# A change to a kernel

A Trainium2 kernel in raw Bass. Each change is traced through the code before it is run; then its result is given, and at the end why.

## The inputs

From the reference program:

~~~python
D_MODEL = 1024
BATCH = 1
SEQ = 1024
DEPTH = 2
CTX_LEN = 256
GRID_W = 64
ROPE_BASE = 10000.0
Q_BLOCK = 128
RMS_EPS = 1e-6
LN_EPS = 1e-5
A_WIDTH = 512
A_KERNEL = 31
B_HEADS = 4
B_HEAD_DIM = 64
B_V_DIM = 2 * B_HEAD_DIM
B_QK_COLS = B_HEADS * 2 * B_HEAD_DIM
B_WIDTH = B_HEADS * B_V_DIM
AB_IN = 2 * A_WIDTH + 2 * B_QK_COLS + B_WIDTH
AB_OUT = A_WIDTH + B_WIDTH
C_HEADS = 16
C_NOPE = 64
C_ROPE = 32
C_V = 64
C_Q_RANK = 768
C_KV_RANK = 256
C_IN = C_Q_RANK + C_KV_RANK + C_ROPE
FFN_HIDDEN = 2816
FFN_KERNEL = 3
N_EVEN = (DEPTH + 1) // 2
N_ODD = DEPTH // 2
kernel_name = 'hybrid_conv_diffattn_mla_dit_trunk'
_drawn_inputs = setup_inputs
def setup_inputs(seed: int = 0) -> dict:
    key = jax.random.key(seed)
    ks = iter(jax.random.split(key, 40))
    def nrm(shape, scale):
        return jax.random.normal(next(ks), shape, jnp.float32) * scale
    def gain(shape):
        return 1.0 + nrm(shape, 0.05)
    D = D_MODEL
    F = FFN_HIDDEN
    return {
        'x': nrm((BATCH, SEQ, D), 1.0),
        'c': nrm((BATCH, D), 1.0),
        'ctx': nrm((BATCH, CTX_LEN, D), 1.0),
        'c_ctx': nrm((D,), 1.0),
        'ada_w': nrm((DEPTH, D, 6 * D), 0.5 * D ** -0.5),
        'ada_b': nrm((DEPTH, 6 * D), 0.02),
        'norm_mix_pre': gain((DEPTH, D)),
        'norm_mix_post': gain((DEPTH, D)),
        'norm_ffn_pre': gain((DEPTH, D)),
        'norm_ffn_post': gain((DEPTH, D)),
        'ffn_w_up': nrm((DEPTH, D, 2 * F), D ** -0.5),
        'ffn_conv_w': nrm((DEPTH, FFN_KERNEL, F), FFN_KERNEL ** -0.5),
        'ffn_conv_b': nrm((DEPTH, F), 0.02),
        'ffn_w_down': nrm((DEPTH, F, D), F ** -0.5),
        'ab_w_in': nrm((N_EVEN, D, AB_IN), D ** -0.5),
        'a_conv_w': nrm((N_EVEN, A_KERNEL, A_WIDTH), A_KERNEL ** -0.5),
        'a_conv_b': nrm((N_EVEN, A_WIDTH), 0.02),
        'a_ln_g': gain((N_EVEN, A_WIDTH)),
        'a_ln_b': nrm((N_EVEN, A_WIDTH), 0.02),
        'b_lambda': nrm((N_EVEN, 4, B_HEAD_DIM), 0.1),
        'b_subln': gain((N_EVEN, B_V_DIM)),
        'ab_w_out': nrm((N_EVEN, AB_OUT, D), AB_OUT ** -0.5),
        'c_w_in': nrm((N_ODD, D, C_IN), D ** -0.5),
        'c_q_norm': gain((N_ODD, C_Q_RANK)),
        'c_kv_norm': gain((N_ODD, C_KV_RANK)),
        'c_w_uq': nrm((N_ODD, C_Q_RANK, C_HEADS * (C_NOPE + C_ROPE)), C_Q_RANK ** -0.5),
        'c_w_ukv': nrm((N_ODD, C_KV_RANK, C_HEADS * (C_NOPE + C_V)), C_KV_RANK ** -0.5),
        'c_w_out': nrm((N_ODD, C_HEADS * C_V, D), (C_HEADS * C_V) ** -0.5),
    }
def setup_inputs(seed=0):
    import zlib
    import numpy as np
    out = dict(_drawn_inputs(seed))
    spreads = {}
    factors = {'norm_mix_pre': 3.671,
     'norm_ffn_post': 2.856,
     'ffn_conv_b': 7.992,
     'a_conv_b': 7.653,
     'a_ln_g': 5.226,
     'a_ln_b': 8.0,
     'b_lambda': 7.274,
     'b_subln': 3.791,
     'c_q_norm': 8.0,
     'c_kv_norm': 3.805}
    for name, (base, spread) in spreads.items():
        noise = np.random.default_rng([zlib.crc32(name.encode()), seed]).standard_normal(out[name].shape)
        drawn = base * np.exp(spread * noise) if base else spread * noise
        out[name] = jnp.asarray(drawn.astype(out[name].dtype))
    for name, factor in factors.items():
        out[name] = (out[name] * factor).astype(out[name].dtype)
    return out
~~~

## The kernel

This version passes the check below. Parts that the changes do not touch are left out, as marked.

~~~python
import math
from collections import namedtuple
from contextlib import ExitStack, contextmanager
import numpy as np
import concourse.bass as bass
from concourse import mybir
F32 = mybir.dt.float32
F32R = mybir.dt.float32r
ALU = mybir.AluOpType
ACT = mybir.ActivationFunctionType
AX = mybir.AxisListType
P = 128
BANK = 512
BLOCK = 32
D = 1024
KD = D // P
# ... lines 17 to 25 left out
A_WIDTH = 512
A_KERNEL = 31
B_HEADS = 4
# ... lines 29 to 39 left out
MIX_SHIFT, MIX_SCALE, MIX_GATE, FFN_SHIFT, FFN_SCALE, FFN_GATE = range(6)
def token_chunks(tokens):
    return [(a, min(BANK, tokens - a)) for a in range(0, tokens, BANK)]
class Signal:
    def __init__(self, sem, ahead=0, step=1):
        self.sem, self.ahead, self.step = sem, ahead, step
    def nth(self, n):
        return n * self.step + (1 + self.ahead) * self.step
@contextmanager
def stage(nc, name, signals, ahead=(), inherited=()):
    ahead = dict(ahead)
    handles = [nc.alloc_semaphore(name=f"{name}_{n}") for n in signals]
# ... lines 52 to 63 left out
def row(ap_1d, n=P):
    return ap_1d.rearrange("(a n) -> a n", a=1).broadcast_to([n, ap_1d.shape[0]])
def column(ap_1d):
    return ap_1d.rearrange("(k p) -> p k", p=P)
class Modulation:
    SIGNALS = ["ada0_in", "ada1_in", "ada2_in", "bias0_in", "bias1_in", "bias_clear", "ada_read", "row_done",
               "row0_stored", "row1_stored"]
    TILES = 4
    def __init__(self, nc, ctx, name, s, silu, mod, ada_w, ada_b, first, groups, width, ks, ring, ps):
        def sb(label, shape):
            return ctx.enter_context(nc.sbuf_tensor(f"{name}_{label}", shape, F32))
        self.s, self.silu, self.mod, self.ada_w, self.ada_b = s, silu, mod, ada_w, ada_b
        self.first, self.groups, self.width, self.ks, self.ring = first, groups, width, ks, ring
        self.pieces = KD // ks
        self.columns = self.TILES * width
        self.w = sb("ada_w", [P, ring, ks, self.columns])
        self.bias = sb("ada_b", [P, 2, width])
        self.rows = sb("mod_rows", [P, 2, width])
        self.ps = ps
        self.ada_in, self.bias_in = (s.ada0_in, s.ada1_in, s.ada2_in), (s.bias0_in, s.bias1_in)
        self.stored = (s.row0_stored, s.row1_stored)
# ... lines 85 to 94 left out
        src = self.ada_w[layer].rearrange("(k p) n -> p k n", p=P)
# ... lines 96 to 133 left out
    def stores_over(self, eng):
        for j in range(min(2, self.groups)):
            eng.wait_ge(self.stored[j].sem, 32 * len(range(j, self.groups, 2)))
class TokenTail:
    SIGNALS = ["half_set", "rows_in", "gs_done", "x0_in", "x1_in", "x2_in", "square", "rstd_step", "rstd", "post_step", "x_new",
               "x0_stored", "x1_stored", "x2_stored", "pre_step", "h_done", "h_turned", "h_hi", "h_lo"]
    def __init__(self, nc, ctx, name, s, post, pre, kinds, turns, ident, home=None):
        def sb(label, shape, dt=F32):
            return ctx.enter_context(nc.sbuf_tensor(f"{name}_{label}", shape, dt))
        self.s, self.post, self.pre, self.kinds, self.ident = s, post, pre, kinds, ident
# ... lines 144 to 150 left out
        self.rows = sb("rows", [P, kinds * (3 if post and pre else 1 if post else 2), D])
# ... lines 152 to 191 left out
    def stores_over(self, sp):
        for j, stored in enumerate(self.x_stored):
            sp.wait_ge(stored.sem, 16 * len(range(j, self.turns, 3)))
# ... lines 195 to 288 left out
    def __init__(self, nc, ctx):
        self.q, self.k_hi, self.k_lo = (ctx.enter_context(nc.sbuf_tensor(f"da_first_{n}", [P, 2, T], F32R))
                                        for n in ("q", "k_hi", "k_lo"))
        self.lam = ctx.enter_context(nc.sbuf_tensor("da_lam", [P, 4, B_DIM], F32))
        self.loaded = nc.alloc_semaphore(name="first_head_in")
        self.conv_stored = nc.alloc_semaphore(name="last_conv_stored")
# ... lines 295 to 298 left out
    rows = B_HEADS * 2 * B_DIM
# ... lines 300 to 307 left out
    def __init__(self, nc, ctx, head):
        self.raw = ctx.enter_context(nc.sbuf_tensor("ab_raw", [P, 2, KD, P], F32))
        self.w_hi, self.w_lo = head.pieces(head.k_hi), head.pieces(head.k_lo)
        self.work = ctx.enter_context(nc.sbuf_tensor("ab_work", [P, KD * T], F32))
        self.cols = ctx.enter_context(nc.sbuf_tensor("ab_cols", [P, 2, KD, 2], F32))
        self.h = self.work[:, :].rearrange("p (k n) -> p k n", n=T)
    def shares(self, *shapes):
        a = 0
        for shape in shapes:
# ... lines 317 to 321 left out
    AT = A_WIDTH // P
# ... lines 323 to 329 left out
    ident = consts[0]
    PARTS = 2 * D // BANK
    SS, MS, RSTD = range(3)
    h, cols = inputs.h, inputs.cols
    with ExitStack() as ctx:
        def sb(label, shape, dt=F32):
            return ctx.enter_context(nc.sbuf_tensor(f"norm_{label}", shape, dt))
# ... lines 337 to 340 left out
        gain_col = sb("gain", [P, KD])
# ... lines 342 to 358 left out
        def tokens(t):
            return slice(t * P, (t + 1) * P)
# ... lines 361 to 485 left out
    AT = A_WIDTH // P
# ... lines 487 to 492 left out
        def sb(label, shape, dt=F32):
            return ctx.enter_context(nc.sbuf_tensor(f"ab_{label}", shape, dt))
        raw, w_hi, w_lo, h, cols = inputs.raw, inputs.w_hi, inputs.w_lo, inputs.h, inputs.cols
# ... lines 496 to 560 left out
            def weights(piece):
                if piece >= 2:
                    act.wait_ge(full[piece % 2].sem, NC * (piece // 2))
                hi(piece, w_hi[:, piece % 2, :, :])
# ... lines 565 to 655 left out
            def weights(piece):
                lo(piece, w_hi[:, piece % 2, :, :], w_lo[:, piece % 2, :, :])
# ... lines 658 to 845 left out
    handles = {n: nc.alloc_semaphore(name=f"{name}_{n}") for n in signals}
# ... lines 847 to 850 left out
    SIGNALS = ["next0_in", "next1_in", "next2_in", "next_hi", "next_ready"]
    RING = 3
    def __init__(self, w, hi, lo):
        self.w, self.hi, self.lo = w, hi, lo
        self.width = w.shape[1]
# ... lines 856 to 872 left out
    SIGNALS = ["first_in", "first_hi", "first_lo"]
    GATE = 1
    def __init__(self, w_up, hi, lo):
        self.w_up, self.hi, self.lo = w_up, hi, lo
    def load(self, sp, raw, signal):
        src = self.w_up.rearrange("(k p) (two f) -> p k two f", p=P, two=2)[:, :, self.GATE, 0:P]
# ... lines 879 to 886 left out
    def __init__(self, lower, upper):
        self.lower, self.upper = lower, upper
    def at(self, k):
        return self.lower[:, k, :] if k < KD // 2 else self.upper[:, k - KD // 2, :]
def ffn(nc, name, tokens, h_hi, h_lo, y_sum, w_up, conv_w, conv_b, w_down, first, residual=None, following=None, home=None):
# ... lines 892 to 902 left out
        def sb(label, shape, dt=F32):
            return ctx.enter_context(nc.sbuf_tensor(f"{name}_{label}", shape, dt))
# ... lines 905 to 1138 left out
QP = 2
class Fills:
    def __init__(self, groups):
        self.turned, self.product = [], []
        units, n = len(groups), 0
        for u in range(units + 1):
# ... lines 1145 to 1147 left out
            if u and u % QP == 0:
                self.product.append(n)
                n += 1
# ... lines 1151 to 1162 stand in the diff
    def groups(n):
        first = unit(n)[1]
        return [list(range(a, min(a + 4, KT))) for a in range(first, KT, 4)]
    ADA_GROUPS = (2 * 6 * D - ada_first) // D
# ... lines 1167 to 1187 left out
    with ExitStack() as ctx:
        def sb(label, shape, dt=F32):
            return ctx.enter_context(nc.sbuf_tensor(f"da_{label}", shape, dt))
        q_st = [head.q, sb("q_stacked", [P, 2, T], F32R)]
        k_hi = [head.k_hi, sb("k_hi", [P, 2, T], F32R)]
        k_lo = [head.k_lo, sb("k_lo", [P, 2, T], F32R)]
        v = sb("v", [P, 2, KT, P])
        e1 = sb("e1", [P, 3, T])
        e2 = sb("e2", [P, 2, T])
        pt = sb("pt", [P, 2, KT + 1, QP * P])
        o_t = sb("o", [P, 2, QP * P])
        lam_t = head.lam
        lam_prod = sb("lam_prod", [P, 2, B_DIM])
        lam_small = sb("lam_small", [P, 8])
        stats = sb("stats", [P, 4, 8])
        s_ps = ctx.enter_context(nc.psum_tensor("da_scores", [P, 2, 3 * BANK], F32))
        t_ps = ctx.enter_context(nc.psum_tensor("da_turned", [P, 2, BANK], F32))
        s = ctx.enter_context(stage(nc, "da", [
            "qk0_in", "qk1_in", "v0_in", "v1_in", "lam_step", "lam_exp", "lam_done",
            "s1_full", "s2_full", "max1", "max2", "exp1", "exp2", "inverse", "factor", "p_done",
            "t_full", "t_copied", "o_full", "o_out", "o0_stored", "o1_stored"] + Modulation.SIGNALS,
# ... lines 1209 to 1215 stand in the diff
        @block.sync
        def _(sp):
            def next_head(h):
# ... lines 1219 to 1221 left out
                load_heads(sp, qk, h, q_st[j], k_hi[j], k_lo[j], qk_in[j].sem)
# ... lines 1223 to 1241 left out
            values(3)
# ... lines 1243 to 1248 stand in the diff
            act.activation(lam_small[:, 2:4], lam_small[:, 0:2], ACT.Exp).then_inc(s.lam_exp.sem, 1)
            def exponentials(n):
                first = unit(n)[1] * P
                for half, e, mx, done in ((0, e1[:, n % 3, :], s.max1, s.exp1), (1, e2[:, n % 2, :], s.max2, s.exp2)):
                    act.wait_ge(mx.sem, n + 1)
                    if half == 0 and n >= 3:
                        act.wait_ge(s.t_full.sem, copies_before[n - 3])
# ... lines 1256 to 1260 left out
            def turn_copy(n):
                pair, cols = n // QP, slice(n % QP * P, (n % QP + 1) * P)
# ... lines 1263 to 1276 left out
        def _(dve):
# ... lines 1278 to 1314 left out
            for n in range(ALL + QP + 1):
# ... lines 1316 to 1321 left out
                if n and window(n - 1) is not None:
# ... lines 1323 to 1329 stand in the diff
                    .then_inc(o_stored[pair % 2].sem, 16)
# ... lines 1331 to 1338 stand in the diff
                u, first = unit(n)
                j = n // NU % 2
                full, exp = ((s.s1_full, s.exp1), (s.s2_full, s.exp2))[half]
                if n == 0 and half == 0:
                    pe.wait_ge(head.loaded, 16 * head.LOADS)
                elif n % NU == 0 and half == 0:
                    pe.wait_ge(qk_in[j].sem, 16 * head.LOADS * (n // NU // 2 + j))
# ... lines 1346 to 1358 left out
                    pe.wait_ge({"t_copied": s.t_copied, "o_out": s.o_out, "row_done": s.row_done}[sem].sem, value)
# ... lines 1360 to 1386 left out
            for n in range(ALL + QP):
                for at in range(3):
                    if n < ALL and at < len(groups(n)):
                        turned(n, at)
                    if n + 2 < ALL and at < 2:
                        scores(n + 2, at)
                if pair_at(n) is not None:
                    product(pair_at(n))
# ... lines 1395 to 1413 stand in the diff
        return 0 if t < XT else 1
# ... lines 1415 to 1429 stand in the diff
        ones = sb("ones", [P, P])
        minus_half = sb("minus_half", [P, NORMS])
        ps = ctx.enter_context(nc.psum_tensor("out0_ps", [P, 2, D], F32))
        turned_ps = ctx.enter_context(nc.psum_tensor("out0_turned", [P, 2, BANK], F32))
        sums_ps = ctx.enter_context(nc.psum_tensor("out0_sums", [P, BANK], F32))
# ... lines 1435 to 1447 stand in the diff
        def tokens(t):
            return slice(t * P, (t + 1) * P)
        def stat(at, part, t):
            return small[:, at + part, t:t + 1]
# ... lines 1452 to 1464 stand in the diff
                if t < 3:
                    sp.wait_ge(s.w_ready.sem, X + t + 1)
                else:
                    sp.wait_ge(x_stored[t % 3].sem, 16 * (t // 3))
                    sp.wait_ge(s.h_done.sem, t - 2)
                sp.dma_start(work[:, X + t % 3, :], x_old(t)).then_inc(x_in[t % 3].sem, 16)
# ... lines 1471 to 1498 stand in the diff
                inputs(t + 2)
                if t == N - 1:
                    sp.wait_ge(x_stored[(N - 3) % 3].sem, 16 * ((N - 3) // 3 + 1))
                    sp.wait_ge(s.h_done.sem, N - 2)
# ... lines 1503 to 1508 left out
        def _(pe):
            def mean(t):
# ... lines 1511 to 1517 stand in the diff
                mm.then_inc(s.mean_full.sem, 1)
            def sums(t):
# ... lines 1520 to 1525 stand in the diff
                    mm = pe.matmul(stat_ps[:, B_HEADS:NORMS], sq[:, k, :], ones[:, 0:1], start=k == 0, stop=k == AT - 1)
                mm.then_inc(s.stat_full.sem, 1)
            def spread(t):
# ... lines 1529 to 1534 stand in the diff
                mm.then_inc(s.spread.sem, 1)
            def step(t, k, half):
                cols_ = slice(half * BANK, (half + 1) * BANK)
                return exact_product(pe, ps[:, t % 2, cols_], y_hi[:, k, tokens(t)], y_lo[:, k, tokens(t)],
                                     w_hi.at(k)[:, cols_], w_lo.at(k)[:, cols_], k == 0, k == KD - 1)
            def turn(t):
                pe.wait_ge(s.h_done.sem, t + 1)
                if t:
                    pe.wait_ge(s.f_done.sem, t)
                for k in range(KD):
                    mm = pe.transpose(turned_ps[:, k // 4, k % 4 * P:(k % 4 + 1) * P], work[:, H, k * P:(k + 1) * P],
# ... lines 1546 to 1555 stand in the diff
                if t >= N:
                    continue
# ... lines 1558 to 1560 left out
                if t == 0:
                    for k in range(KD):
# ... lines 1563 to 1571 stand in the diff
                    continue
                for k in range(KD):
# ... lines 1574 to 1583 left out
        def _(act):
            def weights(k):
                act.wait_ge(w_in[k].sem, 16)
                act.activation(w_hi.at(k), work[:, k, :], ACT.Copy).then_inc(s.w_hi_done.sem, 1)
            def square_heads(t):
                if t >= N:
                    return
                act.wait_ge(uo_in[t % 2].sem, 32 * (t // 2 + 1))
                if t:
                    act.wait_ge(s.stat_full.sem, t)
                act.activation(sq[:, AT:KD, :], uo[:, t % 2, AT:KD, :], ACT.Square).then_inc(s.squared.sem, 1)
            def square_line(t):
                if t >= N:
                    return
                act.wait_ge(s.centred.sem, t + 1)
                act.activation(sq[:, 0:AT, :], uo[:, t % 2, 0:AT, :], ACT.Square).then_inc(s.squared.sem, 1)
# ... lines 1600 to 1610 stand in the diff
                if t >= 2:
                    act.wait_ge(s.x_done.sem, t - 1)
# ... lines 1613 to 1628 left out
            def modulated(t):
# ... lines 1630 to 1635 left out
                for k in range(part):
                    ins = act.activation(work[:, F, k * P:(k + 1) * P], turned_ps[:, k // 4, k % 4 * P:(k % 4 + 1) * P],
                                         ACT.Identity, scale=cols[:, kind(t), 0, k:k + 1],
                                         bias=cols[:, kind(t), 1, k:k + 1])
                ins.then_inc(s.f_done.sem, 1)
# ... lines 1641 to 1657 stand in the diff
                square_heads(t + LEAD)
                finish(t + 1)
                square_line(t + LEAD)
# ... lines 1661 to 1667 left out
        def _(dve):
            def weights(k):
                dve.wait_ge(s.w_hi_done.sem, k + 1)
                dve.tensor_tensor(w_lo.at(k), work[:, k, :], w_hi.at(k).bitcast(F32), ALU.subtract)\
                   .then_inc(s.w_ready.sem, 1)
            def spread_over(ap):
                return ap.rearrange("p (a n) -> p a n", a=1).broadcast_to([P, AT, P])
            def centre(t):
                if t >= N:
                    return
                dve.wait_ge(s.mean_full.sem, t + 1)
                part = uo[:, t % 2, 0:AT, :]
                dve.scalar_tensor_tensor(out=part, in0=spread_over(mean_ps), scalar=-1.0 / A_WIDTH, in1=part,
                                         op0=ALU.mult, op1=ALU.add).then_inc(s.centred.sem, 1)
            def mean_squares(t):
                if t >= N:
                    return
                dve.wait_ge(s.stat_full.sem, t + 1)
                dve.tensor_scalar(ms[:, t, 0:B_HEADS], stat_ps[:, 0:B_HEADS], 1.0 / P, RMS_EPS, ALU.mult, ALU.add)
                dve.tensor_scalar(ms[:, t, B_HEADS:NORMS], stat_ps[:, B_HEADS:NORMS], 1.0 / A_WIDTH, LN_EPS,
                                  ALU.mult, ALU.add).then_inc(s.ms_done.sem, 1)
            def normalise(t):
# ... lines 1690 to 1693 left out
                dve.tensor_tensor(line, line, spread_over(line_ps), ALU.mult).then_inc(s.normed.sem, 1)
                dve.scalar_tensor_tensor(out=heads, in0=heads, scalar=gains[:, 2 * AT:],
                                         in1=head_ps[:, :].rearrange("p (k n) -> p k n", n=P), op0=ALU.mult,
                                         op1=ALU.mult).then_inc(s.normed.sem, 1)
            def split(t):
                if t >= N:
                    return
                dve.wait_ge(s.y_hi_done.sem, t + 1)
# ... lines 1702 to 1714 stand in the diff
                    dve.tensor_tensor(g, g, work[:, JUNK, :], ALU.mult).then_inc(s.gates_done.sem, 1)
                dve.wait_ge(s.gates_done.sem, 2)
# ... lines 1717 to 1734 left out
            def last_half(t):
# ... lines 1736 to 1738 left out
                for k in range(half, KD):
                    dve.tensor_scalar(work[:, F, k * P:(k + 1) * P], turned_ps[:, k // 4, k % 4 * P:(k % 4 + 1) * P],
                                      cols[:, kind(t), 0, k:k + 1], cols[:, kind(t), 1, k:k + 1], ALU.mult, ALU.add)\
                       .then_inc(s.last_f.sem, 1)
                dve.wait_ge(s.last_f.sem, half)
                f = work[:, F, half * P:KD * P].rearrange("p (k n) -> p k n", n=P)
                hi = y_hi[:, half:KD, tokens(t)]
                dve.tensor_copy(hi, f).then_inc(s.last_hi.sem, 1)
# ... lines 1747 to 1767 stand in the diff
                if t == N:
# ... lines 1769 to 1808 left out
def project_out(nc, name, y_hi, y_lo, tokens, weights, post, pre, x_old, x_new, ident, first):
    N = tokens // P
    with ExitStack() as ctx:
        w_hi, w_lo = weights.hi, weights.lo
        y = weights.raw
        ps = ctx.enter_context(nc.psum_tensor(f"{name}_ps", [P, 2, D], F32))
# ... lines 1815 to 1832 left out
        def _(pe):
            for t in range(N + 2):
                if t < N:
# ... lines 1836 to 1838 left out
                    if t == 0:
                        for k in range(KD):
                            pe.wait_ge(s.w_ready.sem, k + 1)
                            for half in range(2):
                                cols = slice(half * BANK, (half + 1) * BANK)
# ... lines 1844 to 1898 left out
def project_latents(nc, y_sum, post, pre, x_old, x_new, w_hi, w_lo, q_gain, kv_gain, cq, ckv, k_pe, ident):
    N = TT
    SPLITS = ((0, 0, BANK), (1, BANK, C_Q_RANK - BANK), (2, C_Q_RANK, C_IN - C_Q_RANK))
    LATENTS = C_Q_RANK + C_KV_RANK
    LT = LATENTS // P
    QT = C_Q_RANK // P
    gate_rows, post_gain = post
    scale_rows, shift_rows, pre_gain = pre
# ... lines 1907 to 1921 left out
    with ExitStack() as ctx:
        def sb(label, shape, dt=F32):
            return ctx.enter_context(nc.sbuf_tensor(f"lat_{label}", shape, dt))
# ... lines 1925 to 1928 left out
        post_row = sb("post_gain", [P, D])
        gates = sb("gates", [P, 2, D])
        cols = sb("cols", [P, 2, 2, KD])
        gain_col = sb("gain_col", [P, KD])
        small = sb("small", [P, 6, N])
        h_hi = sb("h_hi", [P, 2, KD, P], F32R)
        h_lo = sb("h_lo", [P, 2, KD, P], F32R)
        p_t = sb("p", [P, 2, C_IN])
        out_t = sb("out", [P, 2, LT + 1, P])
        gains = sb("gains", [P, LATENTS])
# ... lines 1939 to 1941 left out
        ps = ctx.enter_context(nc.psum_tensor("lat_ps", [P, 3, BANK], F32))
# ... lines 1943 to 2181 left out
    for dst, src in ((k[0], k_parts[0]), (q[0], q_parts[0]), (q[1], q_parts[1]), (k[1], k_parts[1])):
        sp.dma_start(dst[0:C_NOPE, :].bitcast(F32), src[h * C_NOPE:(h + 1) * C_NOPE, :]).then_inc(signal, 16)
    first = C_HEADS * C_NOPE + h * C_ROPE
    for dst, src in zip(q, q_parts):
        sp.dma_start(dst[C_NOPE:C_NOPE + C_ROPE, :].bitcast(F32), src[first:first + C_ROPE, :]).then_inc(signal, 16)
def load_positions(sp, k, k_parts, signal):
    for dst, src in zip(k, k_parts):
# ... lines 2189 to 2204 left out
    N = len(items)
# ... lines 2206 to 2213 left out
        def sb(label, shape, dt=F32):
            return ctx.enter_context(nc.sbuf_tensor(f"up_{label}", shape, dt))
# ... lines 2216 to 2232 left out
        x_in, w_in = (s.x0_in, s.x1_in), (s.w0_in, s.w1_in)
# ... lines 2234 to 2252 left out
        def tile_of(kind, j):
            return 3 * j if kind == "pe" else j // 2 * 3 + 1 + j % 2
# ... lines 2255 to 2261 left out
            def weights(m):
                if m >= 2:
                    sp.wait_ge(s.w_split.sem, m - 1)
                if m < GROUPS:
                    sp.dma_start(w_raw[:, m % 2, 0:KK * KV_W].rearrange("p (k n) -> p k n", k=KK),
                                 w_ukv.rearrange("(k p) n -> p k n", p=P)[:, :, m * KV_W:(m + 1) * KV_W])\
                      .then_inc(w_in[m % 2].sem, 16)
                else:
                    g = m - GROUPS
                    sp.dma_start(w_raw[:, m % 2, :].rearrange("p (k n) -> p k n", k=CK),
                                 w_uq.rearrange("(k p) n -> p k n", p=P)[:, :, g * Q_W:(g + 1) * Q_W])\
                      .then_inc(w_in[m % 2].sem, 16)
# ... lines 2274 to 2516 left out
def latent_attention(nc, y_hi, y_lo, q_parts, k_parts, v_rows, ident, w_raw, w_out, q_first, k_first, first_in,
# ... lines 2518 to 2521 left out
    PAIRS = UNITS // 2
# ... lines 2523 to 2525 left out
    FILLS = 7
# ... lines 2527 to 2540 left out
    with ExitStack() as ctx:
        def sb(label, shape, dt=F32):
            return ctx.enter_context(nc.sbuf_tensor(f"mla_{label}", shape, dt))
# ... lines 2544 to 2550 left out
        o_t = sb("o", [P, 2, 2, P])
        neg_max = sb("neg_max", [P, UNITS])
        sums = sb("sums", [P, UNITS])
# ... lines 2554 to 2744 left out
        def _(pool):
            def spread(p):
                pool.wait_ge(s.inverted.sem, p + 1)
                if p >= 2:
                    pool.wait_ge(s.t_full.sem, fills(fill(2 * p - 3, 2)))
                pool.tensor_copy(inv_rows[:, p % 2, :].rearrange("p (a b) -> p a b", b=C_V),
                                 inv[:, 2 * p:2 * p + 2].rearrange("p (a b) -> p a b", b=1)
                                 .broadcast_to([P, 2, C_V])).then_inc(s.inv_spread.sem, 1)
# ... lines 2753 to 2771 left out
def trunk(nc, i, consts, ropes, out):
    def scratch(label, *shape):
        return nc.dram_tensor(f"scratch_{label}", list(shape), F32, kind="Internal").ap()
    mod = scratch("mod", 2, 2 * 6 * D)
    conv_out = scratch("conv", A_WIDTH, T)
    qk = [scratch(f"qk_{part}", 4 * B_HEADS * B_DIM, T) for part in ("hi", "lo")]
    v_rows = scratch("v", T, A_WIDTH)
    def mods(layer, part, kinds=2):
        first = (layer * 6 + part) * D
        return [mod[r, first:first + D] for r in range(kinds)]
    x = i.x[0]
    ctx_rows = i.ctx[0]
    with ExitStack() as ctx:
        def sb(label, shape, dt=F32):
            return ctx.enter_context(nc.sbuf_tensor(label, shape, dt))
        ident, turn_a, turn_c = (sb(n, [P, P]) for n in ("ident", "turn_a", "turn_c"))
        silu = sb("silu", [P, KD, BLOCK])
        heads = ExitStack()
        head = FirstHead(nc, heads)
        with ExitStack() as layer0:
            inputs = FirstInputs(nc, layer0, head)
            first_norm(nc, inputs, silu, (ident, turn_a, turn_c), consts, i.c[0], i.c_ctx, i.ada_w[0, :, 0:2 * D],
                       i.ada_b[0, 0:2 * D], i.norm_mix_pre[0], x, ctx_rows, i.ab_w_in[0])
            h_hi = layer0.enter_context(nc.sbuf_tensor("h_hi0", [P, KD, T], F32R))
            h_lo = layer0.enter_context(nc.sbuf_tensor("h_lo0", [P, KD, T], F32R))
# ... lines 2797 to 2803 stand in the diff
        x1, x2, x3 = (scratch(n, T, D) for n in ("x1", "x2", "x3"))
        def tile_of(rows):
            return lambda t: rows[t * P:(t + 1) * P, :]
        with ExitStack() as layer0:
            y_hi = layer0.enter_context(nc.sbuf_tensor("y_hi0", [P, KD, T], F32R))
            y_lo = layer0.enter_context(nc.sbuf_tensor("y_lo0", [P, KD, T], F32R))
# ... lines 2810 to 2818 stand in the diff
                ring.close()
                cq, ckv, k_pe = scratch("cq", C_Q_RANK, SEQ), scratch("ckv", C_KV_RANK, T), scratch("k_pe", C_ROPE, T)
                project_latents(nc, y_sum, (mods(0, FFN_GATE), i.norm_ffn_post[0]),
# ... lines 2822 to 2826 left out
        with ExitStack() as layer1:
            first_head = ExitStack()
            q_first, k_first = ([first_head.enter_context(nc.sbuf_tensor(f"{name}_first_{part}", [C_NOPE + C_ROPE, n],
                                                                     F32R, side="right")) for part in ("hi", "lo")]
                                for name, n in (("q", SEQ), ("k", T)))
            first_in, last_stored = (nc.alloc_semaphore(name=n) for n in ("first_in", "last_stored"))
            project_heads(nc, q_parts, k_parts, mla_v, cq, ckv, k_pe, i.c_w_uq[0], i.c_w_ukv[0], ropes[2], ropes[3],
                          turn_c, q_first, k_first, first_in, last_stored)
            y_hi = layer1.enter_context(nc.sbuf_tensor("y_hi1", [P, KD, SEQ], F32R))
            y_lo = layer1.enter_context(nc.sbuf_tensor("y_lo1", [P, KD, SEQ], F32R))
# ... lines 2837 to 2840 left out
            first = FirstWeights(i.ffn_w_up[1], *(layer1.enter_context(nc.sbuf_tensor(f"ring1_{n}", [P, 4, D], F32R))
# ... lines 2842 to 2847 left out
            with nc.sbuf_tensor("y_sum1", [P, XT, D], F32, side="right") as y_sum:
# ... lines 2849 to 2882 left out
~~~

## The check

Each version is built for the chip and then run in the instruction-level simulator with its race detector on. The run must end, and the outputs must be finite and agree with the reference within bounds. A version can fail by a data race, a semaphore race, a deadlock, NaN or inf, wrong values, a read of memory that it has not written, or a refusal by the build. The simulator fills memory that was never written with NaN and refuses most reads of bytes that still belong to an earlier tile. The race detector takes semaphore waits and drains, with what follows from them, as order. Queue order serves between TensorE's matmuls and transposes, except in the row-tile case below; on another engine it does not order a compute instruction's write after an earlier compute instruction's read, whatever the distance. It also counts as data races, when nothing orders them, two engines on one PSUM bank and 32-partition quadrant, reads included; two matmuls from different row tiles of one tiling mode into one bank and quadrant; and two Pool instructions in which different Q7 cores both read or both write the same 16 partitions, the cores being counted from each operand's start partition. A wait on an engine's compute instruction covers its earlier compute instructions. Most reads of SBUF or PSUM bytes last written under another tensor's name are refused, padding included.

## Change 1, to the kernel above

~~~diff
--- before.py
+++ after.py
@@ -1151,12 +1151,14 @@
         self.count = n
         self.turns_before = [sum(len(g) for g in groups[:u]) for u in range(units)]
         self.turns = n - len(self.product)
-def diff_attention(nc, head, o_heads, qk, v_rows, ident, silu, mod, ada_w, ada_b, ada_first):
+def diff_attention(nc, head, joined, o_heads, qk, v_rows, ident, silu, mod, ada_w, ada_b, ada_first):
     KT = T // P
     UNITS = [(u, 0) for u in range(XT)] + [(u, XT) for u in range(XT, TT)]
     NU = len(UNITS)
     ALL = B_HEADS * NU
     PAIRS = NU // QP
+    POOL_PAIRS = ALL // QP - 2
+    FIRST_PAIR = (B_HEADS - 1) * PAIRS
     chunks = token_chunks(T)
     def unit(n):
         return UNITS[n % NU]
@@ -1209,7 +1211,7 @@
             inherited=(head.loaded, head.conv_stored)))
         qk_in, v_in = [s.qk0_in, s.qk1_in], [s.v0_in, s.v1_in]
         o_stored = [s.o0_stored, s.o1_stored]
-        m = Modulation(nc, ctx, "da", s, silu, mod, ada_w, ada_b, ada_first, ADA_GROUPS, D // 4, KD, 2,
+        m = Modulation(nc, ctx, "da", s, silu, mod, ada_w, ada_b, ada_first, ADA_GROUPS, D // 4, KD, 1,
                        lambda g: t_ps[:, ada_fill[g] % 2, 0:D // 4])
         block = ctx.enter_context(nc.Block())
         NEG_MAX, SUMS, INVERSE, FACTOR = 0, 2, 4, 6
@@ -1243,6 +1245,25 @@
             m.load(sp, 7)
             m.load(sp, 8)
             m.load(sp, 9)
+            for k in range(KD):
+                joined.load_weights(sp, k)
+            sp.wait_ge(s.row0_stored.sem, 64)
+            sp.wait_ge(s.row1_stored.sem, 32)
+            joined.load_rows(sp)
+            sp.wait_ge(o_stored[FIRST_PAIR % 2].sem, 16 * (FIRST_PAIR // 2 + 1))
+            joined.load_tokens(sp, 0)
+            joined.load_tokens(sp, 1)
+            for pair in range(POOL_PAIRS, ALL // QP):
+                h, at = pair // PAIRS, pair % PAIRS
+                sp.wait_ge(s.o_out.sem, pair + 1)
+                sp.dma_start(o_heads[h * P:(h + 1) * P, at * QP * P:(at + 1) * QP * P], o_t[:, pair % 2, :])\
+                  .then_inc(joined.signals.tail_stored.sem, 16)
+            g = ADA_GROUPS - 1
+            a = ada_first + g * m.columns
+            sp.wait_ge(s.row_done.sem, g + 1)
+            for r in range(2):
+                sp.dma_start(mod[r, a:a + m.columns].rearrange("(j n) -> j n", j=m.TILES), m.rows[r:P:BLOCK, g % 2, :])\
+                  .then_inc(joined.signals.tail_stored.sem, 16)
         @block.scalar
         def _(act):
             act.wait_ge(s.lam_step.sem, 2)
@@ -1323,7 +1344,7 @@
                     m.add(dve, window(n - 1))
         @block.gpsimd
         def _(pool):
-            for pair in range(ALL // QP):
+            for pair in range(POOL_PAIRS):
                 h, at = pair // PAIRS, pair % PAIRS
                 pool.wait_ge(s.o_out.sem, pair + 1)
                 pool.dma_start(o_heads[h * P:(h + 1) * P, at * QP * P:(at + 1) * QP * P], o_t[:, pair % 2, :])\
@@ -1331,8 +1352,8 @@
                 if pair % 2:
                     m.store(pool, pair // 2)
             for j in range(2):
-                pool.wait_ge(o_stored[j].sem, 16 * (ALL // QP // 2))
-            m.stores_over(pool)
+                pool.wait_ge(o_stored[j].sem, 16 * (POOL_PAIRS // 2))
+                pool.wait_ge(m.stored[j].sem, 32 * len(range(j, ADA_GROUPS - 1, 2)))
         @block.tensor
         def _(pe):
             def scores(n, half):
@@ -1395,19 +1416,58 @@
                 if window(n) is not None:
                     free(ada_fill[window(n)])
                     m.product(pe, window(n))
+class JoinInputs:
+    SIGNALS = ["uo0_in", "uo1_in", "small_in", "cols_in", "gates_in", "w0_in", "w1_in", "w2_in", "w3_in", "w4_in", "w5_in",
+               "w6_in", "w7_in", "tail_stored"]
+    def __init__(self, nc, ctx, conv_out, o_heads, ln_g, ln_b, subln, w_out, gate_rows, scale_rows, shift_rows, pre_gain):
+        def sb(label, shape):
+            return ctx.enter_context(nc.sbuf_tensor(f"out0_{label}", shape, F32, side="right"))
+        self.conv_out, self.o_heads, self.ln_g, self.ln_b, self.subln = conv_out, o_heads, ln_g, ln_b, subln
+        self.w_out, self.gate_rows, self.scale_rows, self.shift_rows = w_out, gate_rows, scale_rows, shift_rows
+        self.pre_gain = pre_gain
+        self.work = sb("work", [P, 8, D])
+        self.uo = sb("uo", [P, 2, KD, P])
+        self.gates = sb("gates", [P, 2, D])
+        self.cols = sb("cols", [P, 2, 2, KD])
+        self.gain_col = sb("gain_col", [P, KD])
+        self.gains = sb("gains", [P, 2 * (A_WIDTH // P) + 1])
+        self.handles = [nc.alloc_semaphore(name=f"out0_{n}") for n in self.SIGNALS]
+        self.signals = namedtuple("Signals", self.SIGNALS)(*(Signal(h, 0, 16) for h in self.handles))
+        self.uo_in = [self.signals.uo0_in, self.signals.uo1_in]
+        self.w_in = [self.signals.w0_in, self.signals.w1_in, self.signals.w2_in, self.signals.w3_in, self.signals.w4_in,
+                     self.signals.w5_in, self.signals.w6_in, self.signals.w7_in]
+    def load_tokens(self, sp, t):
+        AT = A_WIDTH // P
+        for src, a in ((self.conv_out, 0), (self.o_heads, AT)):
+            sp.dma_start(self.uo[:, t % 2, a:a + AT, :], src.rearrange("(k p) n -> p k n", p=P)[:, :, t * P:(t + 1) * P])\
+              .then_inc(self.uo_in[t % 2].sem, 16)
+    def load_weights(self, sp, k):
+        sp.dma_start(self.work[:, k, :], self.w_out[k * P:(k + 1) * P, :]).then_inc(self.w_in[k].sem, 16)
+    def load_rows(self, sp):
+        AT, s = A_WIDTH // P, self.signals
+        sp.dma_start(self.gains[:, 0:AT], column(self.ln_g), allow_slow_non_contiguous=True).then_inc(s.small_in.sem, 16)
+        sp.dma_start(self.gains[:, AT:2 * AT], column(self.ln_b), allow_slow_non_contiguous=True)\
+          .then_inc(s.small_in.sem, 16)
+        sp.dma_start(self.gains[:, 2 * AT:], column(self.subln)).then_inc(s.small_in.sem, 16)
+        for r in range(2):
+            sp.dma_start(self.cols[:, r, 0, :], column(self.scale_rows[r]), allow_slow_non_contiguous=True)\
+              .then_inc(s.cols_in.sem, 16)
+            sp.dma_start(self.cols[:, r, 1, :], column(self.shift_rows[r]), allow_slow_non_contiguous=True)\
+              .then_inc(s.cols_in.sem, 16)
+        sp.dma_start(self.gain_col[:, :], column(self.pre_gain), allow_slow_non_contiguous=True).then_inc(s.cols_in.sem, 16)
+        for r in range(2):
+            sp.dma_start(self.gates[:, r, :], row(self.gate_rows[r])).then_inc(s.gates_in.sem, 16)
 class OutWeights:
     def __init__(self, nc, ctx, name, raw, first):
         self.raw = raw
         self.hi, self.lo = (Halves(ctx.enter_context(nc.sbuf_tensor(f"{name}_w_{n}", [P, KD // 2, D], F32R)), upper)
                             for n, upper in (("hi", first.hi), ("lo", first.lo)))
-def join_project(nc, y_hi, y_lo, conv_out, o_heads, ln_g, ln_b, subln, w_out, post, pre, x_old, x_new, ident, first):
+def join_project(nc, joined, y_hi, y_lo, post_gain, x_old, x_new, ident, first):
     AT = A_WIDTH // P
     N = TT
     LEAD = 2
     NORMS = B_HEADS + 1
     X, H, F, JUNK = 2, 5, 6, 7
-    gate_rows, post_gain = post
-    scale_rows, shift_rows, pre_gain = pre
     SS, MS, RSTD = 0, 1, 2
     POST, PRE = 0, 3
     def kind(t):
@@ -1415,15 +1475,11 @@
     with ExitStack() as ctx:
         def sb(label, shape, dt=F32):
             return ctx.enter_context(nc.sbuf_tensor(f"out0_{label}", shape, dt))
-        work = sb("work", [P, 8, D])
+        work, uo, gates, cols, gain_col, gains = (joined.work, joined.uo, joined.gates, joined.cols, joined.gain_col,
+                                                  joined.gains)
         w_hi, w_lo = (Halves(sb(f"w_{n}", [P, KD // 2, D], F32R), upper)
                       for n, upper in (("hi", first.hi), ("lo", first.lo)))
-        uo = sb("uo", [P, 2, KD, P])
         sq = sb("sq", [P, KD, P])
-        gates = sb("gates", [P, 2, D])
-        cols = sb("cols", [P, 2, 2, KD])
-        gain_col = sb("gain_col", [P, KD])
-        gains = sb("gains", [P, 2 * AT + 1])
         ms = sb("ms", [P, N, NORMS])
         rstd = sb("rstd", [P, N, NORMS])
         small = sb("small", [P, 6, N])
@@ -1435,13 +1491,12 @@
         head_ps = ctx.enter_context(nc.psum_tensor("out0_heads", [P, BANK], F32))
         mean_ps, stat_ps, line_ps = sums_ps[:, 0:P], sums_ps[:, P:P + NORMS], sums_ps[:, 2 * P:3 * P]
         s = ctx.enter_context(stage(nc, "out0", [
-            "uo0_in", "uo1_in", "small_in", "w0_in", "w1_in", "w2_in", "w3_in", "w4_in", "w5_in", "w6_in", "w7_in", "cols_in", "gates_in", "gain_in", "x0_in", "x1_in", "x2_in",
+            "gain_in", "x0_in", "x1_in", "x2_in",
             "x0_stored", "x1_stored", "x2_stored", "set", "half_set", "w_hi_done", "w_ready", "cols_done", "gates_done",
             "mean_full", "centred", "squared", "stat_full", "ms_done", "rstd_done", "spread", "normed", "silu_done", "first_in", "first_hi", "first_lo",
             "y_hi_done", "y_ready", "y_full", "y_copied", "post_squared", "post_ms", "post_rstd", "post_step",
-            "x_done", "pre_squared", "pre_ms", "pre_rstd", "h_done", "h_turned", "f_done", "h_hi", "h_lo", "last_f", "last_hi"]))
-        uo_in = [s.uo0_in, s.uo1_in]
-        w_in = [s.w0_in, s.w1_in, s.w2_in, s.w3_in, s.w4_in, s.w5_in, s.w6_in, s.w7_in]
+            "x_done", "pre_squared", "pre_ms", "pre_rstd", "h_done", "h_turned", "f_done", "h_hi", "h_lo", "last_f", "last_hi"], inherited=joined.handles))
+        uo_in, w_in, loaded = joined.uo_in, joined.w_in, joined.signals
         x_in, x_stored = [s.x0_in, s.x1_in, s.x2_in], [s.x0_stored, s.x1_stored, s.x2_stored]
         block = ctx.enter_context(nc.Block())
         first_raw = work[:, X + (N - 3) % 3, :]
@@ -1452,13 +1507,9 @@
         @block.sync
         def _(sp):
             def inputs(t):
-                if t >= N:
-                    return
-                if t >= 2:
+                if t < N:
                     sp.wait_ge(s.y_ready.sem, t - 1)
-                for src, a in ((conv_out, 0), (o_heads, AT)):
-                    sp.dma_start(uo[:, t % 2, a:a + AT, :], src.rearrange("(k p) n -> p k n", p=P)[:, :, tokens(t)])\
-                      .then_inc(uo_in[t % 2].sem, 16)
+                    joined.load_tokens(sp, t)
             def load_x(t):
                 if t >= N:
                     return
@@ -1471,28 +1522,10 @@
             def store_x(t):
                 sp.wait_ge(s.x_done.sem, t + 1)
                 sp.dma_start(x_new(t), work[:, X + t % 3, :]).then_inc(x_stored[t % 3].sem, 16)
-            def weights(k):
-                sp.dma_start(work[:, k, :], w_out[k * P:(k + 1) * P, :]).then_inc(w_in[k].sem, 16)
-            inputs(0)
-            sp.dma_start(gains[:, 0:AT], column(ln_g), allow_slow_non_contiguous=True).then_inc(s.small_in.sem, 16)
-            sp.dma_start(gains[:, AT:2 * AT], column(ln_b), allow_slow_non_contiguous=True).then_inc(s.small_in.sem, 16)
-            sp.dma_start(gains[:, 2 * AT:], column(subln)).then_inc(s.small_in.sem, 16)
-            for k in range(2):
-                weights(k)
-            inputs(1)
-            for k in range(2, KD):
-                weights(k)
-            for r in range(2):
-                sp.dma_start(cols[:, r, 0, :], column(scale_rows[r]), allow_slow_non_contiguous=True)\
-                  .then_inc(s.cols_in.sem, 16)
-                sp.dma_start(cols[:, r, 1, :], column(shift_rows[r]), allow_slow_non_contiguous=True)\
-                  .then_inc(s.cols_in.sem, 16)
-            sp.dma_start(gain_col[:, :], column(pre_gain), allow_slow_non_contiguous=True).then_inc(s.cols_in.sem, 16)
-            inputs(2)
-            for r in range(2):
-                sp.dma_start(gates[:, r, :], row(gate_rows[r])).then_inc(s.gates_in.sem, 16)
+            sp.wait_ge(loaded.tail_stored.sem, 64)
             for t in range(3):
                 load_x(t)
+            inputs(2)
             sp.wait_ge(s.w_ready.sem, KD)
             sp.dma_start(work[:, JUNK, :], row(post_gain)).then_inc(s.gain_in.sem, 16)
             for t in range(1, N + 1):
@@ -1511,7 +1544,9 @@
                 if t >= N:
                     return
                 pe.wait_ge(uo_in[t % 2].sem, 32 * (t // 2 + 1))
-                if t:
+                if t == 1:
+                    pe.wait_ge(s.ms_done.sem, 1)
+                elif t:
                     pe.wait_ge(s.normed.sem, 2 * t)
                 for k in range(AT):
                     mm = pe.matmul(mean_ps, ones[:, :], uo[:, t % 2, k, :], start=k == 0, stop=k == AT - 1)
@@ -1520,6 +1555,8 @@
                 if t >= N:
                     return
                 pe.wait_ge(s.squared.sem, 2 * t + 2)
+                if t == 1:
+                    pe.wait_ge(s.normed.sem, 1)
                 for j in range(B_HEADS):
                     pe.matmul(stat_ps[:, j:j + 1], sq[:, AT + j, :], ones[:, 0:1], start=True, stop=True)
                 for k in range(AT):
@@ -1529,6 +1566,10 @@
                 if t >= N:
                     return
                 pe.wait_ge(s.rstd_done.sem, t + 1)
+                if t == 0:
+                    pe.wait_ge(s.centred.sem, 2)
+                elif t == 1:
+                    pe.wait_ge(s.normed.sem, 2)
                 pe.transpose(line_ps, rstd[:, t, B_HEADS:NORMS].broadcast_to([P, P]), ident[:, :])
                 for j in range(B_HEADS):
                     mm = pe.transpose(head_ps[:, j * P:(j + 1) * P], rstd[:, t, j:j + 1].broadcast_to([P, P]), ident[:, :])
@@ -1546,10 +1587,11 @@
                                       ident[:, :])
                 mm.then_inc(s.h_turned.sem, 1)
             pe.wait_ge(s.set.sem, 1)
-            for t in range(LEAD):
-                mean(t)
-                sums(t)
-                spread(t)
+            mean(0)
+            sums(0)
+            mean(1)
+            spread(0)
+            sums(1)
             for t in range(N + 2):
                 if t >= 2:
                     turn(t - 2)
@@ -1563,9 +1605,11 @@
                         pe.wait_ge(s.w_ready.sem, k + 1)
                         for half in range(2):
                             mm = step(t, k, half)
-                        if k == 2:
+                        if k == 0:
+                            spread(1)
+                        if k == 4:
                             mean(LEAD)
-                        if k == 5:
+                        if k == 6:
                             sums(LEAD)
                     mm.then_inc(s.y_full.sem, 1)
                     spread(LEAD)
@@ -1600,11 +1644,12 @@
             def finish(t):
                 if t >= N:
                     return
-                act.wait_ge(s.normed.sem, 2 * t + 2)
+                act.wait_ge(s.normed.sem, 2 * t + 1)
                 for k in range(AT):
                     act.activation(uo[:, t % 2, k, :], uo[:, t % 2, k, :], ACT.Silu, scale=gains[:, k:k + 1],
                                    bias=gains[:, AT + k:AT + k + 1]).then_inc(s.silu_done.sem, 1)
                 act.wait_ge(s.silu_done.sem, AT * (t + 1))
+                act.wait_ge(s.normed.sem, 2 * t + 2)
                 act.activation(y_hi[:, :, tokens(t)], uo[:, t % 2, :, :], ACT.Copy).then_inc(s.y_hi_done.sem, 1)
             def copy(t):
                 act.wait_ge(s.y_full.sem, t + 1)
@@ -1641,17 +1686,18 @@
                 act.wait_ge(s.f_done.sem, t + 1)
                 act.activation(y_hi[:, 0:part, tokens(t)], work[:, F, 0:part * P].rearrange("p (k n) -> p k n", n=P),
                                ACT.Copy).then_inc(s.h_hi.sem, 1)
-            act.wait_ge(s.small_in.sem, 48)
+            act.wait_ge(loaded.small_in.sem, 48)
             square_heads(0)
-            square_line(0)
             weights(0)
             weights(1)
+            square_line(0)
+            for k in range(2, 6):
+                weights(k)
+            square_heads(1)
+            square_line(1)
             finish(0)
-            square_heads(1)
-            weights(2)
-            square_line(1)
-            for k in range(3, KD):
-                weights(k)
+            weights(6)
+            weights(7)
             for t in range(N + 3):
                 if 1 <= t < N + 1:
                     copy(t - 1)
@@ -1702,13 +1748,13 @@
                 dve.tensor_tensor(y_lo[:, :, tokens(t)], uo[:, t % 2, :, :], y_hi[:, :, tokens(t)].bitcast(F32),
                                   ALU.subtract).then_inc(s.y_ready.sem, 1)
             def prepare():
-                dve.wait_ge(s.cols_in.sem, 80)
+                dve.wait_ge(loaded.cols_in.sem, 80)
                 for r in range(2):
                     c = cols[:, r, 0, :]
                     dve.tensor_scalar(c, c, 1.0, None, ALU.add).then_inc(s.cols_done.sem, 1)
                     dve.wait_ge(s.cols_done.sem, 2 * r + 1)
                     dve.tensor_tensor(c, c, gain_col[:, :], ALU.mult).then_inc(s.cols_done.sem, 1)
-                dve.wait_ge(s.gates_in.sem, 32)
+                dve.wait_ge(loaded.gates_in.sem, 32)
                 dve.wait_ge(s.gain_in.sem, 16)
                 for r in range(2):
                     g = gates[:, r, :]
@@ -1747,21 +1793,24 @@
                 dve.wait_ge(s.last_hi.sem, 1)
                 dve.tensor_tensor(y_lo[:, half:KD, tokens(t)], f, hi.bitcast(F32), ALU.subtract).then_inc(s.last_hi.sem, 1)
             dve.memset(ones[:, :], 1.0).then_inc(s.set.sem, 1)
-            dve.wait_ge(s.small_in.sem, 48)
+            dve.wait_ge(loaded.small_in.sem, 48)
             dve.tensor_scalar(gains[:, 2 * AT:], gains[:, 2 * AT:], 1.0 - LAMBDA_INIT, None, ALU.mult)\
                .then_inc(s.set.sem, 1)
             dve.wait_ge(s.set.sem, 2)
             centre(0)
-            mean_squares(0)
             weights(0)
             weights(1)
+            weights(2)
+            mean_squares(0)
+            weights(3)
+            centre(1)
+            weights(4)
             normalise(0)
+            weights(5)
             split(0)
-            centre(1)
-            weights(2)
             mean_squares(1)
-            for k in range(3, KD):
-                weights(k)
+            weights(6)
+            weights(7)
             for t in range(N + 3):
                 normalise(t + 1)
                 centre(t + LEAD)
@@ -2797,7 +2846,10 @@
             project_conv_diff(nc, inputs, head, i.b_lambda[0], h_hi, h_lo, conv_out, qk, v_rows, i.ab_w_in[0], i.a_conv_w[0], i.a_conv_b[0],
                               ropes[0], ropes[1], turn_a)
         o_heads = scratch("o_heads", A_WIDTH, T)
-        diff_attention(nc, head, o_heads, qk, v_rows, ident, silu, mod, i.ada_w, i.ada_b, 2 * D)
+        joining = ExitStack()
+        joined = JoinInputs(nc, joining, conv_out, o_heads, i.a_ln_g[0], i.a_ln_b[0], i.b_subln[0], i.ab_w_out[0],
+                            mods(0, MIX_GATE), mods(0, FFN_SCALE), mods(0, FFN_SHIFT), i.norm_ffn_pre[0])
+        diff_attention(nc, head, joined, o_heads, qk, v_rows, ident, silu, mod, i.ada_w, i.ada_b, 2 * D)
         heads.close()
         def old_rows(t):
             return x[t * P:(t + 1) * P, :] if t < XT else ctx_rows[(t - XT) * P:(t - XT + 1) * P, :]
@@ -2810,9 +2862,8 @@
             ring = ExitStack()
             first = FirstWeights(i.ffn_w_up[0], *(ring.enter_context(nc.sbuf_tensor(f"ring0_{n}", [P, 4, D], F32R))
                                                   for n in ("hi", "lo")))
-            join_project(nc, y_hi, y_lo, conv_out, o_heads, i.a_ln_g[0], i.a_ln_b[0], i.b_subln[0], i.ab_w_out[0],
-                         (mods(0, MIX_GATE), i.norm_mix_post[0]),
-                         (mods(0, FFN_SCALE), mods(0, FFN_SHIFT), i.norm_ffn_pre[0]), old_rows, tile_of(x1), ident, first)
+            join_project(nc, joined, y_hi, y_lo, i.norm_mix_post[0], old_rows, tile_of(x1), ident, first)
+            joining.close()
             with nc.sbuf_tensor("y_sum0", [P, TT, D], F32, side="right") as y_sum:
                 ffn(nc, "ffn0", T, y_hi, y_lo, y_sum, i.ffn_w_up[0], i.ffn_conv_w[0], i.ffn_conv_b[0],
                     i.ffn_w_down[0], first, following=NextWeights(i.c_w_in[0], y_hi, y_lo))
~~~

### Trace

1. The hunks in order:
 - `diff_attention` takes `joined` and adds `POOL_PAIRS` and `FIRST_PAIR`.
 - The `Modulation` ring goes from 2 to 1 (`da_ada_w`).
 - SP gets the join weight, row and token loads, then the last two `o_heads` stores and the last `mod` row stores, on `tail_stored`.
 - Pool stops two pairs and one group earlier.
 - The new `JoinInputs` holds `work`, `uo`, `gates`, `cols`, `gain_col` and `gains`, all `side="right"`.
 - `join_project` drops those tiles and loads and waits for `tail_stored` on SP.
 - PE, ACT and DVE prologues are reordered around the `sums_ps` bank, `normed`, `ms_done` and `centred`.
 - `trunk` opens and closes `joining`.

2. Numbers: T=1280, NU=10, ALL=40, 20 pairs, `POOL_PAIRS`=18, `FIRST_PAIR`=15, `ADA_GROUPS`=(12288-2048)/1024=10. Pool stores pairs 0..17 and, at odd pairs, groups 0..8. Its end waits are 16*9 on each `o_stored`, 160 on `row0_stored` (groups 0,2,4,6,8) and 128 on `row1_stored` (1,3,5,7). All are reachable and exact.

3. Does SP read `mod` too early? `load_rows` needs MIX_GATE (group 0), FFN_SHIFT (group 1) and FFN_SCALE (group 2). `wait_ge(s.row0_stored.sem, 64)` covers groups 0 and 2, and 32 on `row1_stored` covers group 1. The counts match the columns.

4. Does `load_tokens(sp, 0)` and `(sp, 1)` read finished `o_heads`? Columns 0..255 come from pairs 0, 5, 10 and 15. `o_stored[1] >= 128` covers 1,3,..,15, but pairs 0 and 10 count on `o_stored[0]`. Pair 12 reuses pair 10's `o_t` slot, and pair 15's store waits for `o_out` 16, so the slot-reuse wait would carry the order. That wait and the one on `conv_stored` are in left-out lines.

5. Ring 1: could SP block itself? `load(g)` would now wait for group g-1 instead of g-2. Loads 7, 8 and 9 follow `values(3)`, so no head load sits behind them. Earlier placements are left out and no cycle is visible.

6. Space in attention, bytes per partition: constants and silu 2560; head 31744; q, k_hi, k_lo 30720; v 10240; e1 15360; e2 10240; pt 22528; o 2048; lam_prod, lam_small and stats 672; `ada_w` 32768; bias and rows 4096. That totals 162976. `JoinInputs` adds 32768+8192+8192+128+32+36=49348, giving 212324 against about 208 KiB. It fits by about 500 bytes, and small alignment padding also fits. The Trainium skill puts usable SBUF on trn2 at about 208 KiB after the descriptor scratch.

7. The `sums_ps` bank. The order is `mean(0)`, `sums(0)`, `mean(1)`, `spread(0)`, `sums(1)`.
 - `mean(1)` waits for `ms_done` 1, so DVE has read `stat_ps`.
 - `spread(0)` waits for `centred` 2, so DVE has read `mean_ps`.
 - `sums(1)` waits for `normed` 1, so `line_ps` has been read; `head_ps` is another bank.
 - `spread(1)` at k=0 waits for `normed` 2 and `rstd_done` 2.
 - `mean(2)` at k=4 waits for `normed` 4, which needs `spread(1)`, already issued.
 No overlap is found.

8. Prologue waiting. ACT does heads 0, weights 0 and 1, line 0, weights 2..5, heads 1, line 1, `finish(0)`. Line 1 needs `centred` 2; DVE reaches `centre(1)` after `weights(3)`, which needs `w_hi_done` 4, given earlier. `finish(0)` needs `normed`; `normalise(0)` follows `weights(4)`. `mean_squares(1)` needs `sums(1)`, whose `squared` 4 ACT gives before `finish(0)`. No cycle. `finish` waits for `normed` 1 before Silu on the line half and 2 before copying the whole, which matches the two increments.

9. The removed loads: `inputs(2)` keeps `y_ready >= 1`; tokens 0 and 1 come from `JoinInputs` with the same 32 per tile. `cols` still counts 80, `gates` 32, `small_in` 48.

10. The tail stores. SP issues pairs 18 and 19 from `o_t[:, 0, :]` and `o_t[:, 1, :]` and two stores from `m.rows`, 4*16=64 on `tail_stored`, and nothing in the attention block waits for them. Pool's end waits cover only pairs up to 17 and groups up to 8. So the DMAs may still be reading `da_o` when the attention tiles are released. The Trainium skill's DMA page says most of the fixed 2 µs is completion latency, and that the ordering available is the full completion semaphore.

11. Who writes those bytes next? With tiles placed from the left in order, `da_o` starts at 2560+31744+30720+10240+15360+10240+22528 = 123392 and ends at 125440. After `heads.close()` the left side restarts at 2560: `y_hi0` to 43520, `y_lo0` to 84480, `ring0_hi` to 100864, `ring0_lo` to 117248. The first `sb` tile in `join_project` is now `out0_w_hi`, 117248..133632, since `work` moved to the right. Its k=1 row is 121344..125440, which contains all of `da_o`. `m.rows` at 160928..162976 lies above the join tiles, which end near 155300.

12. Does anything order ACT's `weights(1)` after those DMAs? ACT waits for `small_in` 48, `uo_in[0]` 32 and `w_in[0]`, `w_in[1]` at 16. All those loads were issued before the tail stores, and their completion says nothing of them. The only wait is `sp.wait_ge(loaded.tail_stored.sem, 64)`, on SP, gating `load_x`; `weights(0)` and `weights(1)` use nothing SP issues after it. Is the end of the block enough? The code of `stage` is left out; Pool waits explicitly, by semaphore, for its own stores, and nothing in the attention block waits so for SP's tail stores. An SP drain empties the engine, while these transfers run on the DMA engines. The write to `out0_w_hi` is therefore unordered with the DMA read of `da_o`.

13. Ranking: the counts, PSUM order and space hold on the printed lines. The likely failure is a data race in SBUF: the tail stores of pairs 18 and 19 read `da_o` while ACT writes `out0_w_hi[:, 1, :]` over the same bytes. It would also put wrong data into `o_heads` if the overlap came in time, but the detector should report it first. The remaining doubt is the left-out end of the stage and the exact placement of tiles.

Verdict before the run: it fails with a data race (chance of passing: 24 in 100).

### Result

The version failed with a data race.

~~~text
RaceCondition: Single-core race (core 0)
WRITE(out0_w_hi) without proper synchronization with prior op READ(da_o) that updates out0_tail_stored to 16, but this WRITE only waited on out0_tail_stored >= 0 since its last clear or decrement (28 increments before that are not counted). The prior op is SDMA packets on HWDGE queue of SP (qSPDynamicHW) engines 0,1,2,3,4,5,6,7,8,9,10,11,12,13,14,15 (#139 on engine 0).
Prior Instruction I-2814 :  SP DMACopy wait:S[da_o_out]>=19 out=[dt.float32@scratch_o_heads_set+492288:[[1280, 128], [1, 256]]] in=[dt.float32@da_o_set:[[512, 128], [1, 256]]] queue=qSPDynamicHW mode=Copy oob_is_err=True cce_op=AluOpType.bypass single_packet=False ant_dge_precooked=True  update:S[out0_tail_stored]+=16
Current Instruction I-6421 : ACT Activation wait:S[out0_w1_in]>=16 out=[dt.float32r@out0_w_hi_set+1024:[[4096, 128], [1, 1024]]] in=[dt.float32@out0_work_set+1024:[[8192, 128], [1, 1024]], 0, 1, 0] func=ActivationFunctionType.Copy  update:S[out0_w_hi_done]++1
~~~

## Trying a fix

Step 12 found this fault: I-2814, the pair-18 store from `da_o`, raises `out0_tail_stored` by 16, while ACT's I-6421 waits only for `out0_w1_in` before writing `w_hi` row 1. ACT needs `tail_stored` at 64 ahead of `weights(0)`; a wait ending attention would undo the overlap.

~~~diff
--- before.py
+++ after.py
@@ -1689,4 +1689,5 @@
             act.wait_ge(loaded.small_in.sem, 48)
             square_heads(0)
+            act.wait_ge(loaded.tail_stored.sem, 64)
             weights(0)
             weights(1)
~~~

The full 64 means all four tail stores have finished reading, so ACT's `w_hi` writes come after them, and DVE's `w_lo` writes follow through `w_hi_done`. SP issues those stores before the join block, so the wait adds no cycle. No space changes. The risk is another early writer over `m.rows`, if the placement of step 11 is off, or a later race in the reordered prologues that this one hid. Chance of passing: 77 in 100.

The patched version passed the check.

The pass confirms that ACT's wait for the full 64 removes the reported race; it was not run on a chip. The patch cures the fault and gives up overlap between the tail stores and ACT's weight splits. "ahead of `weights(0)`" asks more than step 11 needs: row 0 ends at 121344, below `da_o`, so ahead of `weights(1)` would do. `m.rows` still rests on placement against DVE's first writes; a wait inside attention would mend that.

## Why change 1 failed

The deciding rule, from the message and the Trainium skill's DMA page, is that the full completion semaphore shows a DMA has finished; here ACT's write was not ordered after it, nor after the store in any other way. Before the change, Pool's end waits on `o_stored[j]` and `m.stores_over(pool)` covered every `o_heads` and `mod` row store before the attention tiles were released. A chip has no other order here, so it could store weights into `o_heads`; not run.

The trace in hindsight. The verdict before the run was right. Step 12 decided it, and step 11's placement recounts exactly; the message names the same row.

The left-to-right placement in step 11 was an assumption; the reported pair supports it. Steps 4, 5 and 12 rested partly on left-out lines (slot reuse, the ring's waits, the end of `stage`). The result settles step 12's doubt: leaving the block did not order the store. The patched version keeps `FIRST_PAIR`'s wait and the ring of 1, and it passed with both. Step 10 also named the row stores; the patched version's count of 64 on ACT includes them.

To carry over. When a store's completion wait is moved past the end of the tensor it reads, check that the tensor outlives that wait, or that each write to the reused bytes is ordered after a wait for the full count, the writing engine's own or one that it follows through another semaphore.
